# A change to a kernel

A Trainium2 kernel in raw Bass. Each change is traced through the code before it is run; then its result is given, and at the end why.

## The inputs

From the reference program:

~~~python
D_MODEL = 1024
BATCH = 1
SEQ = 1024
DEPTH = 1
ML_HEADS = 4
ML_HEAD_DIM = 64
ML_WIDTH = ML_HEADS * ML_HEAD_DIM
ML_CHUNK = 64
LRU_WIDTH = 256
LRU_BLOCKS = 4
LRU_BLOCK_DIM = LRU_WIDTH // LRU_BLOCKS
CONV_WIDTH = 4
LRU_C = 8.0
MLA_HEADS = 8
MLA_NOPE = 64
MLA_ROPE = 32
MLA_V = 64
MLA_WIDTH = MLA_HEADS * MLA_V
Q_LORA = 256
KV_LORA = 128
ROPE_THETA = 10000.0
Q_BLOCK = 128
MIX_WIDTH = ML_WIDTH + LRU_WIDTH + MLA_WIDTH
N_GROUPS = 4
EXPERTS_PER_GROUP = 8
N_EXPERTS = N_GROUPS * EXPERTS_PER_GROUP
TOP_K = 2
D_EXPERT = 256
EPS = 1e-6
SPLIT_SIZES = (ML_WIDTH, ML_WIDTH, ML_WIDTH, ML_WIDTH, ML_HEADS, ML_HEADS,
               LRU_WIDTH, LRU_WIDTH,
               Q_LORA, KV_LORA, MLA_ROPE)
N_IN = int(sum(SPLIT_SIZES))
SPLIT_POINTS = [int(v) for v in np.cumsum(SPLIT_SIZES)[:-1]]
kernel_name = "hybrid_mlstm_rglru_mla_hmoe"
~~~

The reference program's inputs, by name, type and shape:

~~~text
x: float32 [1, 1024, 1024]
norm1_g: float32 [1, 1024]
w_in: float32 [1, 1024, 1960]
ml_i_bias: float32 [1, 4]
ml_f_bias: float32 [1, 4]
ml_norm_g: float32 [1, 256]
conv_w: float32 [1, 4, 256]
conv_b: float32 [1, 256]
lru_w_r: float32 [1, 4, 64, 64]
lru_b_r: float32 [1, 256]
lru_w_i: float32 [1, 4, 64, 64]
lru_b_i: float32 [1, 256]
lru_lambda: float32 [1, 256]
lru_norm_g: float32 [1, 256]
q_norm_g: float32 [1, 256]
w_uq: float32 [1, 256, 768]
kv_norm_g: float32 [1, 128]
w_ukv: float32 [1, 128, 1024]
mla_norm_g: float32 [1, 512]
w_out: float32 [1, 1024, 1024]
norm2_g: float32 [1, 1024]
w_group: float32 [1, 1024, 4]
b_group: float32 [1, 4]
w_expert: float32 [1, 1024, 32]
b_expert: float32 [1, 32]
w_gate: float32 [1, 32, 1024, 256]
w_up: float32 [1, 32, 1024, 256]
w_down: float32 [1, 32, 256, 1024]
final_norm_g: float32 [1024]
~~~

## The kernel

This version passes the check below. Parts that the changes do not touch are left out, as marked.

~~~python
from contextlib import ExitStack
import numpy as np
import concourse.bass as bass
from concourse import mybir
F32 = mybir.dt.float32
BF16 = mybir.dt.bfloat16
I32 = mybir.dt.int32
ALU = mybir.AluOpType
ACT = mybir.ActivationFunctionType
AX = mybir.AxisListType
P = 128
D = 1024
S = 1024
NT = S // P
KD = D // P
MLH, MLD = 4, 64
MLW = MLH * MLD
VA = MLD + 1
LRU = 256
CONV = 4
H, NOPE, ROPE, VD = 8, 64, 32, 64
QK = NOPE + ROPE
# ... lines 23 to 36 left out
NOVER = 2 * S // P - 1
# ... lines 38 to 41 left out
def build(nc, t):
    ctx = ExitStack()
    with ctx:
        def sb(name, cols, dt=F32, parts=P):
            return ctx.enter_context(nc.sbuf_tensor(name, [parts, cols], dt))
        def sem(name):
            return ctx.enter_context(nc.semaphore(name))
        mem = sb("mem", 45696)
        def at(a, n, parts=P, p0=0):
            return mem[p0:p0 + parts, a:a + n]
# ... lines 52 to 55 left out
        VAUG = at(R2 + 2048, 2080).rearrange("p (i h n) -> p i h n", i=NT, h=MLH)
        OTOK = at(R2 + 4128, 2048).rearrange("p (i n) -> p i n", i=NT)
# ... lines 58 to 60 left out
        CKVT = at(R3 + 2048, 1024)
        KPT = at(R3 + 3072, 1024)
        R4 = R3 + 4096
        RXP = at(R4, 2 * (S + 3)).rearrange("p (m n) -> p m n", m=2)
        RG = at(R4 + 2054, 2048).rearrange("p (m n) -> p m n", m=2)
        R5 = R4 + 4102
        XB = [at(R5 + 1024 * j, 1024) for j in range(3)]
        CQR = [at(R5 + 3072 + N_LAT * j, N_LAT) for j in range(2)]
# ... lines 69 to 88 stand in the diff
        PTB = [at(R3 + 2048 + 512 * j, 512) for j in range(4)]
        W_OUT = at(R2, 8192).rearrange("p (k n) -> p k n", k=KD)
        X2 = at(8192, 8192).rearrange("p (i n) -> p i n", i=NT)
        XR = [at(R4 + 2054 + 1024 * j, 1024) for j in range(2)]
        YAT = [at(R5 + 512 * j, 512) for j in range(2)]
        G2B = at(R5 + 1024, 1024)
# ... lines 95 to 112 left out
        ONES = sb("ones", P)
        CMASK = sb("cmask", P)
        TMASK = sb("tmask", P)
# ... lines 116 to 121 left out
        GML = sb("gml", MLW)
        GMLA = sb("gmla", H * VD)
        GLRU = sb("glru", 2)
        CW = sb("cw", 2 * CONV)
        CB = sb("cb", 2)
        BR = sb("br", 2)
        BI = sb("bi", 2)
# ... lines 129 to 134 left out
        EPSC = sb("epsc", 1)
# ... lines 136 to 140 left out
        RTMP = sb("rtmp", 4 * H * 16)
        SPT = sb("spt", 16)
        COL = sb("col", NT * 16)
        DEC = sb("dec", 8, parts=MLH)
# ... lines 145 to 151 stand in the diff
        LG = sb("lg", NT * 36)
        RB = sb("rb", 24 * NT)
# ... lines 154 to 161 left out
        IDXC = [sb(f"idxc{j}", 1, I32) for j in range(2)]
        OVE = sb("ove", 32, I32, parts=1)
        ps = [ctx.enter_context(nc.psum_tensor(f"ps{b}", [P, 512], F32)) for b in range(8)]
        x2n_d = nc.dram_tensor("x2n_rows", [S, D], F32, kind="Internal").ap()
# ... lines 166 to 175 left out
        hnt_ps, hnt_act, hnt_dve = sem("hnt_ps"), sem("hnt_act"), sem("hnt_dve")
        proj_ps, proj_act = sem("proj_ps"), sem("proj_act")
        lat_rstd, lat_ready, krp_ready = sem("lat_rstd"), sem("lat_ready"), sem("krp_ready")
        latt_ps, latt_sb = sem("latt_ps"), sem("latt_sb")
# ... lines 180 to 182 left out
        cols_ps, cols_sb = sem("cols_ps"), sem("cols_sb")
        ktm_ps, ktm_sb = sem("ktm_ps"), sem("ktm_sb")
        lam_s, lam_done = sem("lam_s"), sem("lam_done")
        conv_done, lgate_ps, lgate_sb = sem("conv_done"), sem("lgate_ps"), sem("lgate_sb")
        gelu_arg, gelu_sig, gelu_done = sem("gelu_arg"), sem("gelu_sig"), sem("gelu_done")
        lru_a, lru_ratio, lru_root = sem("lru_a"), sem("lru_ratio"), sem("lru_root")
        yr_sq, yr_ps, yr_rstd, yr_done = sem("yr_sq"), sem("yr_ps"), sem("yr_rstd"), sem("yr_done")
# ... lines 190 to 198 stand in the diff
        wout_in, g2_in = sem("wout_in"), sem("g2_in")
        xr_in = [sem(f"xr_in{j}") for j in range(2)]
# ... lines 201 to 208 left out
        pool_waits, zero_set, zero_out = sem("pool_waits"), sem("zero_set"), sem("zero_out")
# ... lines 210 to 220 left out
        STEPS, PROJ = [], []
        def step(kind, a, b=0):
            STEPS.append((kind, a, b))
            if kind in "TF":
                PROJ.append((kind, a, b))
# ... lines 226 to 231 left out
        for i in range(4):
            step("T", i, 1)
            step("T", i, 2)
            if i >= 1:
                step("latent", i - 1)
        step("turn", 4)
        for m in range(6):
            step("F", 0, m)
            if m == 0:
                step("latent", 3)
        for i in range(4, NT):
            if i + 1 < NT:
                step("turn", i + 1)
            for b in range(3):
# ... lines 246 to 254 stand in the diff
        T_COLS = ((C_MK, 512), (C_MO, MLW + 8), (C_CQ, N_LAT))
        F_COLS = (C_MQ, C_MQ + P, C_RX, C_RX + P, C_RG, C_RG + P)
        def job(kind, a, b):
            return PROJ.index((kind, a, b))
# ... lines 259 to 261 left out
            def link(ins):
                count[0] += 1
                ins.then_inc(chain, 1)
                eng.wait_ge(chain, count[0])
            return link
        ORDER = list(reversed(range(NT)))
        ATT = [(i, h) for i in ORDER for h in range(H)]
# ... lines 269 to 277 left out
        def _(sp):
            def load_x(i):
                if i >= 3:
                    sp.wait_ge(hnt_ps, 2 * (i - 2))
# ... lines 282 to 295 left out
                load_x(i)
            sp.wait_ge(zero_set, 1)
# ... lines 298 to 308 stand in the diff
            sp.dma_start(G2B, t["norm2_g"].rearrange("l d -> (l d)").partition_broadcast(P)).then_inc(g2_in, 16)
            for j, i in enumerate(ORDER):
# ... lines 311 to 333 left out
            sp.sem_inc(y_out[0], 16)
            sp.sem_inc(y_out[1], 16)
# ... lines 336 to 360 left out
        def _(pe):
            def turn(out, in_, n=P):
                return pe.transpose(out, in_, IDENT[0:n, 0:n])
            pe.wait_ge(masks_set, 7)
            def norm1_turn(i):
                pe.wait_ge(hn_ready, i + 1)
                for h in range(2):
# ... lines 368 to 372 left out
                    ins.then_inc(hnt_ps, 1)
            def proj(n):
                kind, a, b = PROJ[n]
                bank = ps[4 + n % 4]
                if n >= 4:
                    pe.wait_ge(proj_act, n - 3)
# ... lines 379 to 381 left out
                for k in range(KD):
                    if k == 0:
                        pe.wait_ge(win_in[b if kind == "T" else 3], 16 if kind == "T" else 32)
# ... lines 385 to 391 left out
                ins.then_inc(proj_ps, 1)
            def latent_turn(i):
                pe.wait_ge(lat_ready, i + 1)
                pe.wait_ge(krp_ready, i + 1)
                if i >= 1:
                    pe.wait_ge(latt_sb, i)
# ... lines 398 to 400 left out
                turn(ps[2][0:QK, 3 * P:4 * P], KRP[i % 2]).then_inc(latt_ps, 1)
# ... lines 402 to 412 left out
            pe.wait_ge(latt_sb, NT)
            pe.wait_ge(proj_act, NPROJ)
# ... lines 415 to 428 left out
            for f in range(2):
                pe.wait_ge(conv_done, f + 1)
                for g in range(2):
                    for half in range(2):
                        if j < 4:
                            pe.wait_ge(ktm_sb, j + 1)
                        else:
                            pe.wait_ge(lgate_sb, j - 3)
                        pe.matmul(ps[4 + j % 4][:, :], BD[:, (2 * g + f) * P:(2 * g + f + 1) * P],
                                  LT[f][0][:, half * 512:(half + 1) * 512], start=True, stop=True).then_inc(lgate_ps, 1)
                        j += 1
            pe.wait_ge(rows_done, 5)
            for half in range(2):
                for q in range(4):
                    i = 4 * half + q
                    ins = turn(ps[half][:, q * P:(q + 1) * P], ROWS4[:, i * P:(i + 1) * P])
                ins.then_inc(cols_ps, 1)
            for h in range(MLH):
                ins = pe.matmul(ps[2][:, h * NT:(h + 1) * NT], SEL[:, h * P:(h + 1) * P], DEC[:, :], start=True, stop=True)
# ... lines 448 to 453 stand in the diff
                    pe.wait_ge(pw_ready, c)
                for h in range(MLH):
                    ins = pe.matmul(ps[0][:, h * P:(h + 1) * P], SEL[:, h * P:(h + 1) * P],
                                    ROW_A[:, c * P:(c + 1) * P], start=True, stop=True)
                ins.then_inc(db_ps, 1)
                for par in range(2):
                    for m in range(2):
                        r = slice(64 * par, 64 * par + 64)
# ... lines 462 to 468 stand in the diff
                for par in range(2):
                    for m in range(2):
                        r = slice(64 * par, 64 * par + 64)
                        ins = pe.matmul(ps[4 + par][:, m * VA:(m + 1) * VA], MQT[r, m, c * P:(c + 1) * P],
                                        CST[r, m * VA:(m + 1) * VA], start=True, stop=True)
# ... lines 474 to 523 stand in the diff
                for b in range(2):
                    for k in range(2):
                        ins = pe.matmul(ps[4 + b][:, 0:384], CQT[:, k, i * P:(i + 1) * P],
                                        W_UQ[:, k, b * 384:(b + 1) * 384], start=(k == 0), stop=(k == 1))
                ins.then_inc(q_ps, 1)
            def q_turn(i):
                pe.wait_ge(q_rope, i + 1)
                for b in range(2):
                    if i >= 1:
                        pe.wait_ge(qt_act if b == 0 else qt_dve, i)
                    for q in range(4):
                        ins = turn(ps[6 + b][0:QK, q * P:(q + 1) * P], QTOK[i % 2][:, 4 * b + q, :])
                    ins.then_inc(qt_ps, 1)
            q_proj(0)
            for i in range(NT):
# ... lines 539 to 544 stand in the diff
                    pe.wait_ge(p_ready, n - 1)
                L = (i + 1) * P
                for b in range((L + 511) // 512):
                    w = min(512, L - 512 * b)
                    ins = pe.matmul(ps[2 * (n % 2) + b][:, 0:w], QT[0:QK, i, h, :],
                                    KT[0:QK, h, 512 * b:512 * b + w], start=True, stop=True)
# ... lines 551 to 573 left out
            pe.wait_ge(kv_sb, 24)
            pe.wait_ge(kr_sb, 1)
            pe.wait_ge(qt_act, NT)
# ... lines 577 to 647 left out
            turn(ps[2][:, 0:NBLK], IDR[:, :], NBLK).then_inc(ids_ps, 1)
# ... lines 649 to 697 left out
        def _(act):
# ... lines 699 to 706 left out
            with nc.allow_non_contiguous_dma(reason="small columns"):
# ... lines 708 to 713 left out
                for f in range(2):
                    act.dma_start(CW[:, f * CONV:(f + 1) * CONV], t["conv_w"][0, :, f * P:(f + 1) * P].rearrange("j p -> p j")).then_inc(const_in, 16)
                act.dma_start(CB[:, :], colw(t["conv_b"])).then_inc(const_in, 16)
# ... lines 717 to 719 left out
                act.dma_start(GLRU[:, :], colw(t["lru_norm_g"])).then_inc(const_in, 16)
                act.dma_start(GML[:, :], row(t["ml_norm_g"])).then_inc(const_in, 16)
# ... lines 722 to 734 left out
            def norm1_stats(i):
# ... lines 736 to 738 left out
                act.activation(ST1[:, NT + i:NT + i + 1], ST1[:, NT + i:NT + i + 1], ACT.Exp, scale=-0.5).then_inc(x_rstd, 1)
            def norm1_evac(i):
                act.wait_ge(hnt_ps, 2 * i + 1)
                act.activation(HNT[:, 0:4, i * P:(i + 1) * P], ps[0][:, :].rearrange("p (k n) -> p k n", k=4),
                               ACT.Copy).then_inc(hnt_act, 1)
            def proj_evac(n):
                kind, a, b = PROJ[n]
                bank = ps[4 + n % 4]
                act.wait_ge(proj_ps, n + 1)
                if kind == "F":
# ... lines 749 to 751 left out
                    act.activation(dst, bank[:, :], ACT.Copy).then_inc(proj_act, 1)
                elif b == 0:
                    act.activation(KTOK[:, a, :], bank[:, 0:MLW], ACT.Copy, scale=MLD ** -0.5)
                    act.activation(VAUG[:, a, :, 0:MLD], bank[:, MLW:512].rearrange("p (h n) -> p h n", h=MLH), ACT.Copy).then_inc(proj_act, 1)
                elif b == 1:
                    act.activation(GATES[:, a * 8:a * 8 + 8], bank[:, MLW:MLW + 8], ACT.Copy)
                    act.activation(OTOK[:, a, :], bank[:, 0:MLW], ACT.Exp, scale=-1.0).then_inc(proj_act, 1)
                else:
                    if a >= 2:
                        act.wait_ge(latt_ps, a - 1)
                    act.activation(CQR[a % 2], bank[:, 0:N_LAT], ACT.Copy).then_inc(proj_act, 1)
                    act.wait_ge(proj_act, n + 1)
# ... lines 764 to 769 left out
                    act.activation(ST2[:, o:o + 2], ST2[:, o:o + 2], ACT.Exp, scale=-0.5).then_inc(lat_rstd, 1)
            def latent_evac(i):
# ... lines 772 to 775 left out
                act.activation(KPT[0:QK, s], ps[2][0:QK, 3 * P:4 * P], ACT.Copy).then_inc(latt_sb, 1)
# ... lines 777 to 790 left out
            for kind, dst, bias in ((0, ROW_I, BGI), (1, ROW_F, BGF)):
                for half in range(2):
                    act.wait_ge(gate_ps, 2 * kind + half + 1)
                    act.activation(dst[:, half * 512:(half + 1) * 512], ps[2 * kind + half][0:MLH, :], ACT.Identity,
                                   bias=bias[:, :]).then_inc(gate_rows, 1)
# ... lines 796 to 798 left out
            act.activation(ROW_T, ROW_T, ACT.Ln, bias=ONEC[0:MLH, :]).then_inc(lf_t, 1)
            for j in range(4):
                act.wait_ge(ktm_ps, j + 1)
                m, half = j // 2, j % 2
                act.activation(KTM[:, m, half * 512:(half + 1) * 512], ps[4 + j][:, :], ACT.Copy).then_inc(ktm_sb, 1)
            act.wait_ge(lam_s, 1)
            act.activation(SPT[:, 2:4], SPT[:, 0:2], ACT.Exp, scale=-1.0).then_inc(lam_s, 1)
            act.wait_ge(rows_pre, 1)
            act.activation(ROWS4[32:32 + MLH, :], ROW_T, ACT.Exp).then_inc(rows_done, 1)
            act.activation(ROWS4[64:64 + MLH, :], ROW_T2, ACT.Exp).then_inc(rows_done, 1)
            act.activation(ROWS4[96:96 + MLH, :], ROW_M, ACT.Exp, scale=-1.0).then_inc(rows_done, 1)
            act.activation(DEC[:, :], MPV[:, :], ACT.Exp).then_inc(rows_done, 1)
            act.wait_ge(lam_done, 1)
            for f in range(2):
                XC, R, IV, T, D1 = LT[f]
                act.wait_ge(gelu_arg, f + 1)
                act.activation(D1, T, ACT.Sigmoid, scale=GELU_S).then_inc(gelu_sig, 1)
                for g in range(2):
                    for half in range(2):
                        j = 4 * f + 2 * g + half
                        act.wait_ge(lgate_ps, j + 1)
                        act.activation((R, IV)[g][:, half * 512:(half + 1) * 512], ps[4 + j % 4][:, :], ACT.Sigmoid,
                                       bias=(BR, BI)[g][:, f:f + 1]).then_inc(lgate_sb, 1)
                act.wait_ge(lgate_sb, 4 * f + 4)
                act.wait_ge(gelu_done, f + 1)
                act.activation(T, R, ACT.Tanh, scale=SPT[:, 8 + f:9 + f]).then_inc(lru_a, 1)
                act.wait_ge(lru_a, 2 * f + 1)
                act.activation(R, R, ACT.Exp, scale=SPT[:, 10 + f:11 + f]).then_inc(lru_a, 1)
            for f in range(2):
# ... lines 828 to 885 stand in the diff
                act.wait_ge(s_max, n + 1)
                if n >= 2:
                    act.wait_ge(pt_ps, G0[n - 1])
                for b in range((L + 511) // 512):
                    w = min(512, L - 512 * b)
                    ins = act.activation(PB[n % 2][:, 512 * b:512 * b + w], ps[2 * (n % 2) + b][:, 0:w], ACT.Exp,
                                         bias=NMX[:, n:n + 1],
                                         accum_out=(RSM if b == 0 else RIN)[:, n:n + 1])
                ins.then_inc(p_ready, 1)
            def probs_evac(n):
                i, h = ATT[n]
                for gg in range(G0[n], G0[n + 1]):
                    if gg % 2 == 0:
# ... lines 899 to 902 left out
                        act.activation(PTB[gg % 4][:, 0:w], ps[4][:, 0:w], ACT.Copy).then_inc(pt_act, 1)
            def between(n):
                for t, off in due(n):
                    i = ORDER[t]
                    if off == DUE["sumsq"]:
                        act.wait_ge(pv_sb, H * (t + 1))
                        link(act.activation(JUNK[:, 0:H * VD], YA[:, i, :], ACT.Square, accum_out=ST1[:, i:i + 1]))
                        link(act.activation(ST1[:, NT + i:NT + i + 1], ST1[:, i:i + 1], ACT.Ln, bias=EPSC[:, :], scale=1.0 / (H * VD)))
                        act.activation(ST2[:, i:i + 1], ST1[:, NT + i:NT + i + 1], ACT.Exp, scale=-0.5).then_inc(ya_rstd, 1)
                    if off == DUE["turn"]:
                        act.wait_ge(yat_ps, t + 1)
                        act.activation(YAT[t % 2], ps[7][:, :], ACT.Copy).then_inc(yat_sb, 1)
                    if off == DUE["sumsq2"]:
# ... lines 916 to 918 left out
                        act.activation(ST2[:, NT + i:NT + i + 1], ST1[:, NT + i:NT + i + 1], ACT.Exp, scale=-0.5).then_inc(x2_rstd, 1)
# ... lines 920 to 926 left out
            for j in range(NT):
# ... lines 928 to 930 left out
                act.activation(X2NT[j % 2][:, 0:4, :], ps[2 * (j % 2)][:, :].rearrange("p (k n) -> p k n", k=4), ACT.Copy).then_inc(x2nt_act, 1)
            act.wait_ge(rt_a, 1)
            act.activation(RB[:, 8 * NT:12 * NT], RB[:, 4 * NT:8 * NT], ACT.Exp).then_inc(rt_b, 1)
            act.wait_ge(rt_a, 2)
            act.activation(RB[:, 13 * NT:14 * NT], RB[:, 12 * NT:13 * NT], ACT.Exp).then_inc(rt_b, 1)
            act.wait_ge(idx_ready, 1)
            def rows_evac(u, done):
                act.wait_ge(xgt_ps, done)
                act.activation(XGT[u][:, 0:4, :], ps[0][:, :].rearrange("p (k n) -> p k n", k=4), ACT.Copy).then_inc(xgt_act, 1)
# ... lines 940 to 943 left out
            def y_evac(done):
                act.wait_ge(y_ps, done)
                act.activation(YB[0], ps[6][:, :], ACT.Copy).then_inc(y_act, 1)
            act.sem_inc(xgt_act, 1)
            act.sem_inc(y_act, 1)
# ... lines 949 to 966 left out
            for i in range(NT):
                act.wait_ge(f_sum, i + 1)
                link(act.activation(JUNK[:, :], X2[:, i, :], ACT.Square, accum_out=ST1[:, i:i + 1]))
                link(act.activation(ST1[:, NT + i:NT + i + 1], ST1[:, i:i + 1], ACT.Ln, bias=EPSC[:, :], scale=1.0 / D))
                act.activation(ST2[:, i:i + 1], ST1[:, NT + i:NT + i + 1], ACT.Exp, scale=-0.5).then_inc(f_rstd, 1)
        @block.vector
        def _(dve):
            link = chained(dve, dve_chain)
            dve.memset(EPSC[:, :], EPS).then_inc(masks_set, 1)
            dve.memset(ONEC[:, :], 1.0).then_inc(masks_set, 1)
            dve.memset(VAUG[:, :, :, MLD:], 1.0)
            dve.memset(RXP[:, :, 0:3], 0.0)
            dve.memset(CST[:, :], 0.0).then_inc(state_ready, 1)
            def norm1_apply(i):
                dve.wait_ge(x_rstd, i + 1)
                dve.wait_ge(x_in[i % 3], 16 * (i // 3 + 1))
                dve.scalar_tensor_tensor(XB[i % 3], XB[i % 3], ST1[:, NT + i:NT + i + 1], GB[:, :], ALU.mult, ALU.mult).then_inc(hn_ready, 1)
# ... lines 984 to 989 stand in the diff
                o = 2 * NT + 2 * i
                dve.scalar_tensor_tensor(c[:, 0:QL], c[:, 0:QL], ST2[:, o:o + 1], GQ[:, 0:QL], ALU.mult, ALU.mult)
# ... lines 992 to 995 left out
            for kind, a, b in STEPS:
                if kind == "turn":
# ... lines 998 to 1003 stand in the diff
                    tile_evac(a)
            link(dve.tensor_scalar(SPT[:, 4:6], LAM[:, :], -1.0, None, ALU.mult))
# ... lines 1006 to 1009 left out
            link(dve.reciprocal(w, w))
# ... lines 1011 to 1016 left out
            link(dve.tensor_tensor(acc, acc, w, ALU.mult))
            link(dve.tensor_scalar(acc, acc, 2.0, None, ALU.mult))
# ... lines 1019 to 1024 stand in the diff
            link(dve.scalar_tensor_tensor(ROW_LF, ROW_F, 0.0, ROW_T, ALU.min, ALU.subtract))
            dve.tensor_tensor_scan(ROW_B, ROW_RS, ROW_LF, 0.0, ALU.mult, ALU.add)
            link(dve.tensor_tensor_scan(ROW_M, ROW_LF, ROW_I, 0.0, ALU.add, ALU.max))
            link(dve.tensor_tensor(ROW_A, ROW_B, ROW_M, ALU.subtract))
            dve.tensor_tensor(ROWS4[0:MLH, :], ROW_I, ROW_B, ALU.subtract).then_inc(rows_done, 1)
            chunks = lambda r: r.rearrange("p (c n) -> p c n", c=NT)
            dve.memset(MPV[:, 0:1], 0.0)
            link(dve.tensor_copy(MPV[:, 1:NT].unsqueeze(2), chunks(ROW_M)[:, 0:NT - 1, P - 1:P]))
            dve.wait_ge(rows_done, 1)
# ... lines 1034 to 1052 stand in the diff
                for q in range(4):
                    ins = dve.tensor_copy(col[:, 4 * half + q], ps[half][:, q * P:(q + 1) * P].rearrange("p (k n) -> p k n", k=4)[:, :, 0:MLH])
                ins.then_inc(cols_sb, 1)
            dve.wait_ge(cols_ps, 3)
            dve.tensor_copy(DECB[:, :], ps[2][:, 0:MLH * NT]).then_inc(cols_sb, 1)
            dve.wait_ge(cols_sb, 3)
            def lru(f):
                XC, R, IV, T, D1 = LT[f]
                dve.wait_ge(lru_a, 2 * f + 2)
                link(dve.tensor_scalar(D1, T, 1.0, None, ALU.add))
                link(dve.reciprocal(D1, D1))
                dve.scalar_tensor_tensor(T, T, 2.0, D1, ALU.mult, ALU.mult).then_inc(lru_ratio, 1)
                link(dve.tensor_tensor(IV, IV, XC, ALU.mult))
                dve.wait_ge(lru_root, f + 1)
                link(dve.tensor_tensor(IV, IV, T, ALU.mult))
                link(dve.tensor_tensor_scan(XC, R, IV, 0.0, ALU.mult, ALU.add))
                link(dve.tensor_tensor(RXP[:, f, 3:3 + S], XC, RG[:, f, :], ALU.mult))
# ... lines 1070 to 1088 stand in the diff
                    par, m = h % 2, h // 2
                    r = slice(64 * par, 64 * par + 64)
                    cs = CST[r, m * VA:(m + 1) * VA]
# ... lines 1092 to 1119 stand in the diff
                i, h = ATT[n]
                L = (i + 1) * P
                dve.wait_ge(s_ps, n + 1)
# ... lines 1123 to 1126 left out
                for b in range(nb):
                    w = min(512, L - 512 * b)
                    dst = (NMX if b == 0 else RIN)[:, n:n + 1]
                    ins = dve.tensor_reduce(dst, ps[2 * (n % 2) + b][:, 0:w], AX.X, ALU.max, negate=True)
# ... lines 1131 to 1292 left out
            dve.sem_inc(xgt_dve, 1)
            dve.sem_inc(y_dve, 1)
            dve.sem_inc(h_ready, 1)
# ... lines 1296 to 1328 left out
        def _(pool):
# ... lines 1330 to 1360 left out
            for i in range(NT):
                pool.wait_ge(proj_act, job("T", i, 2) + 1)
# ... lines 1363 to 1372 left out
                pool.tensor_tensor(KRP[i % 2][:, NOPE + 16:QK], c, d, ALU.add).then_inc(krp_ready, 1)
                pool.wait_ge(krp_ready, i + 1)
            pool.wait_ge(proj_ps, NPROJ)
# ... lines 1376 to 1378 left out
            pool.wait_ge(proj_act, NPROJ)
            for f in range(2):
                XC, R, IV, T, D1 = LT[f]
                g = RG[:, f, :]
                link(pool.tensor_tensor(T, g, g, ALU.mult))
                link(pool.tensor_scalar(T, T, GELU_A, 1.0, ALU.mult, ALU.add))
                pool.tensor_tensor(T, T, g, ALU.mult).then_inc(gelu_arg, 1)
# ... lines 1386 to 1403 stand in the diff
                t1, t2 = q[:, :, NOPE:NOPE + 16], q[:, :, NOPE + 16:QK]
                cs = COS[:, i * 16:(i + 1) * 16].unsqueeze(1).broadcast_to([P, H, 16])
                sn = SIN[:, i * 16:(i + 1) * 16].unsqueeze(1).broadcast_to([P, H, 16])
                a, b, c, d = (RTMP[:, w * 128:(w + 1) * 128].rearrange("p (h n) -> p h n", h=H) for w in range(4))
# ... lines 1408 to 1422 left out
            pool.wait_ge(yr_done, 1)
# ... lines 1424 to 1430 left out
            def stand():
                pool.sem_inc(pool_waits, 1)
            def gather(u, col, done):
                pool.tensor_copy(IDXC[u][:, :], col).then_inc(list_ready, 1)
                pool.wait_ge(list_ready, done)
                stand()
                col = IDXC[u][:, :]
                pool.indirect_dma_start(XG[u], None, x2n_d, bass.IndirectOffsetOnAxis(ap=col, axis=0),
                                        bounds_check=S - 1, oob_is_err=False).then_inc(xg_in[u], 16)
# ... lines 1440 to 1481 left out
~~~

## The check

Each version is built for the chip and then run in the instruction-level simulator with its race detector on. The run must end, and the outputs must be finite and agree with the reference within bounds. A version can fail by a data race, a semaphore race, a deadlock, NaN or inf, wrong values, a read of memory that it has not written, or a refusal by the build. The simulator fills memory that was never written with NaN and refuses most reads of bytes that still belong to an earlier tile.

## Change 1, to the kernel above

~~~diff
--- before.py
+++ after.py
@@ -69,20 +69,21 @@
         KRP = [at(R5 + 3072 + 2 * N_LAT + QK * j, QK) for j in range(2)]
         ZERO = at(R5 + 4186, 512)
         ROW_F, ROW_I, ROW_LF, ROW_B, ROW_M, ROW_T, ROW_RS = (at(1024 * j, 1024, MLH) for j in range(7))
-        LT = [[at(7168 + 5120 * f + 1024 * j, 1024) for j in range(5)] for f in range(2)]
+        LT = [[at(R5 + 1024 * f, 1024)] + [at(8192 + 5120 * f + 1024 * j, 1024) for j in range(4)] for f in range(2)]
         ROWS4 = at(17408, 1024)
-        ROW_A = at(18432, 1024, MLH)
+        ROW_A = at(12288, 1024, MLH)
         ROW_T2 = at(19456, 1024, MLH)
         KTM = at(20480, 2048).rearrange("p (m n) -> p m n", m=2)
-        DSB, WSB, PWB = (at(512 * j, MLH * P) for j in range(3))
-        KSB, SQB = at(1536, MLW), at(1792, MLW)
-        INT, NUM = at(2048, MLH * VA), at(2308, MLH * VA)
+        DSB, WSB, PWB = ([at(8192 + 1024 * q + 512 * j, MLH * P) for j in range(2)] for q in range(3))
+        KSB = [at(11264 + 256 * j, MLW) for j in range(2)]
+        INT, NUM = ([at(13312 + 520 * q + 260 * j, MLH * VA) for j in range(2)] for q in range(2))
+        SQ = at(8192, 2048)
         KT = at(0, 8192).rearrange("p (h n) -> p h n", h=H)
         QT = at(8192, 8192).rearrange("p (i h n) -> p i h n", i=NT, h=H)
         V = at(16384, 4096).rearrange("p (i h n) -> p i h n", i=NT, h=H)
         YA = at(20480, 4096).rearrange("p (i n) -> p i n", i=NT)
         W_UQ = at(R5, 1536).rearrange("p (k n) -> p k n", k=2)
-        W_UKV = at(R5 + 1536, 1024).rearrange("p (h n) -> p h n", h=H)
+        W_UKV = at(22528, 1024).rearrange("p (h n) -> p h n", h=H)
         YM = at(R5 + 2560, 2048).rearrange("p (m n) -> p m n", m=2)
         QTOK = [at(R4 + 2054 + 768 * j, 768).rearrange("p (h n) -> p h n", h=H) for j in range(2)]
         PB = [at(R3 + 1024 * j, 1024) for j in range(2)]
@@ -145,7 +146,8 @@
         MPV = sb("mpv", 8, parts=MLH)
         DECB = sb("decb", MLH * NT)
         CST = sb("cst", 2 * VA)
-        DEN = sb("den", 16)
+        DEN = sb("den", MLH)
+        MSS = sb("mss", 3 * NT * MLH)
         NMX = sb("nmx", 64)
         RSM = sb("rsm", 64)
         RIN = sb("rin", 64)
@@ -190,9 +192,10 @@
         db_ps, d_ready, w_ready = sem("db_ps"), sem("d_ready"), sem("w_ready")
         st_ps, pw_ready, ks_ready = sem("st_ps"), sem("pw_ready"), sem("ks_ready")
         inter_ps, inter_sb, upd_ps, state_ready = sem("inter_ps"), sem("inter_sb"), sem("upd_ps"), sem("state_ready")
-        intra_ps, num_ready, mh_ss, mh_rstd, ymt_ready = (sem(n) for n in ("intra_ps", "num_ready", "mh_ss", "mh_rstd", "ymt_ready"))
+        intra_ps, num_ready, mh_sq, mh_ss, mh_rstd, ymt_ready, h_done = (sem(n) for n in (
+            "intra_ps", "num_ready", "mh_sq", "mh_ss", "mh_rstd", "ymt_ready", "h_done"))
         ym_ps, ym_sb = sem("ym_ps"), sem("ym_sb")
-        wu_in, kv_ps, kv_sb, kr_sb = sem("wu_in"), sem("kv_ps"), sem("kv_sb"), sem("kr_sb")
+        wu_in, wuq_in, kv_ps, kv_sb, kr_sb = sem("wu_in"), sem("wuq_in"), sem("kv_ps"), sem("kv_sb"), sem("kr_sb")
         q_ps, q_sb, q_rope, qt_ps, qt_act, qt_dve = (sem(n) for n in ("q_ps", "q_sb", "q_rope", "qt_ps", "qt_act", "qt_dve"))
         s_ps, s_max, p_ready = sem("s_ps"), sem("s_max"), sem("p_ready")
         pt_ps, pt_act, pt_dve, pv_ps, pv_sb = sem("pt_ps"), sem("pt_act"), sem("pt_dve"), sem("pv_ps"), sem("pv_sb")
@@ -246,9 +249,9 @@
                 step("T", i, b)
             if i >= 5:
                 step("latent", i - 1)
-        step("F", 1, 0)
+        step("F", 1, 2)
         step("latent", NT - 1)
-        for m in range(1, 6):
+        for m in (3, 4, 5, 0, 1):
             step("F", 1, m)
         NPROJ = len(PROJ)
         W_PIECES = (((C_MK, 512),), ((C_MO, MLW + 8),), ((C_CQ, N_LAT),), ((C_MQ, 256), (C_RX, 512)))
@@ -298,11 +301,12 @@
             for b in range(NMAIN, NBLK):
                 sp.dma_start(y_d[b * CAP:(b + 1) * CAP, :].rearrange("p (q n) -> p q n", q=2),
                              ZERO.unsqueeze(1).broadcast_to([P, 2, 512])).then_inc(zero_out, 16)
-            sp.wait_ge(hnt_ps, 2 * NT)
-            sp.dma_start(W_UQ, t["w_uq"][0].rearrange("(k p) n -> p k n", p=P)).then_inc(wu_in, 16)
+            sp.wait_ge(proj_ps, NPROJ)
             sp.dma_start(W_UKV, t["w_ukv"][0].rearrange("p (h n) -> p h n", h=H)).then_inc(wu_in, 16)
-            sp.wait_ge(ym_sb, NT)
+            sp.wait_ge(yr_sq, 2)
+            sp.dma_start(W_UQ, t["w_uq"][0].rearrange("(k p) n -> p k n", p=P)).then_inc(wuq_in, 16)
             sp.wait_ge(upd_ps, NT)
+            sp.wait_ge(ym_ps, 4)
             sp.dma_start(W_OUT, t["w_out"][0].rearrange("(k p) n -> p k n", p=P)).then_inc(wout_in, 16)
             sp.wait_ge(kv_ps, 24)
             sp.wait_ge(qt_ps, 2 * NT)
@@ -448,6 +452,13 @@
             ins.then_inc(cols_ps, 1)
             pe.wait_ge(cols_sb, 3)
             pe.wait_ge(lgate_sb, 8)
+            pe.wait_ge(yr_sq, 2)
+            for half in range(2):
+                for f in range(2):
+                    ins = pe.matmul(ps[half][:, :], ONES[:, :], LT[f][3][:, half * 512:(half + 1) * 512],
+                                    start=(f == 0), stop=(f == 1))
+                ins.then_inc(yr_ps, 1)
+            pe.wait_ge(yr_rstd, 2)
             def chunk_front(c):
                 if c >= 1:
                     pe.wait_ge(d_ready, c)
@@ -462,7 +473,7 @@
                         ins = pe.matmul(ps[1 + par][:, m * P:(m + 1) * P], KTM[r, m, c * P:(c + 1) * P],
                                         MQT[r, m, c * P:(c + 1) * P], start=True, stop=True)
                 ins.then_inc(st_ps, 1)
-            def chunk_back(c):
+            def chunk_state(c):
                 pe.wait_ge(state_ready, c + 1)
                 if c >= 1:
                     pe.wait_ge(inter_sb, c)
@@ -474,50 +485,41 @@
                 ins.then_inc(inter_ps, 1)
                 pe.wait_ge(ks_ready, c + 1)
                 for m in range(2):
-                    ins = pe.matmul(ps[6][:, m * 2 * VA:(m + 1) * 2 * VA], KSB[:, m * P:(m + 1) * P],
+                    ins = pe.matmul(ps[6][:, m * 2 * VA:(m + 1) * 2 * VA], KSB[c % 2][:, m * P:(m + 1) * P],
                                     VAUG[:, c, 2 * m:2 * m + 2, :], start=True, stop=True)
                 ins.then_inc(upd_ps, 1)
+            def chunk_intra(c):
                 pe.wait_ge(pw_ready, c + 1)
                 if c >= 1:
                     pe.wait_ge(num_ready, c)
                 for h in range(MLH):
-                    ins = pe.matmul(ps[3][:, h * VA:(h + 1) * VA], PWB[:, h * P:(h + 1) * P], VAUG[:, c, h, :],
+                    ins = pe.matmul(ps[3][:, h * VA:(h + 1) * VA], PWB[c % 2][:, h * P:(h + 1) * P], VAUG[:, c, h, :],
                                     start=True, stop=True)
                 ins.then_inc(intra_ps, 1)
-            def chunk_turn(c):
-                pe.wait_ge(ymt_ready, c + 1)
-                if c >= 1:
-                    pe.wait_ge(ym_sb, c)
-                for m in range(2):
-                    ins = turn(ps[7][:, m * P:(m + 1) * P], NUM[:, m * P:(m + 1) * P])
-                ins.then_inc(ym_ps, 1)
-            pe.wait_ge(ktm_sb, 4)
+            def kv_proj(j):
+                pe.wait_ge(kv_sb, j) if j >= 1 else pe.wait_ge(ktm_sb, 4)
+                if j < 16:
+                    h, half = j // 2, j % 2
+                    ins = pe.matmul(ps[7][0:NOPE, :], W_UKV[:, h, 0:NOPE], CKVT[:, half * 512:(half + 1) * 512], start=True, stop=True)
+                else:
+                    i = j - 16
+                    ins = pe.matmul(ps[7][:, :], CKVT[:, i * P:(i + 1) * P], W_UKV[:, :, NOPE:], start=True, stop=True)
+                ins.then_inc(kv_ps, 1)
+            pe.wait_ge(wu_in, 16)
+            chunk_front(0)
             for c in range(NT):
-                chunk_front(c)
-                chunk_back(c)
-                chunk_turn(c)
-            pe.wait_ge(yr_sq, 2)
-            for half in range(2):
-                for f in range(2):
-                    ins = pe.matmul(ps[half][:, :], ONES[:, :], LT[f][3][:, half * 512:(half + 1) * 512],
-                                    start=(f == 0), stop=(f == 1))
-                ins.then_inc(yr_ps, 1)
-            pe.wait_ge(wu_in, 32)
-            pe.wait_ge(yr_rstd, 2)
-            pe.wait_ge(ym_sb, NT)
-            j = 0
-            for h in range(H):
-                for half in range(2):
-                    if j >= 4:
-                        pe.wait_ge(kv_sb, j - 3)
-                    pe.matmul(ps[j % 4][0:NOPE, :], W_UKV[:, h, 0:NOPE], CKVT[:, half * 512:(half + 1) * 512],
-                              start=True, stop=True).then_inc(kv_ps, 1)
-                    j += 1
-            for i in range(NT):
-                pe.wait_ge(kv_sb, j - 3)
-                pe.matmul(ps[j % 4][:, :], CKVT[:, i * P:(i + 1) * P], W_UKV[:, :, NOPE:],
-                          start=True, stop=True).then_inc(kv_ps, 1)
-                j += 1
+                chunk_state(c)
+                kv_proj(3 * c)
+                if c + 1 < NT:
+                    chunk_front(c + 1)
+                kv_proj(3 * c + 1)
+                chunk_intra(c)
+                kv_proj(3 * c + 2)
+            pe.wait_ge(num_ready, NT)
+            pe.wait_ge(inter_sb, NT)
+            pe.wait_ge(state_ready, NT + 1)
+            pe.wait_ge(kv_sb, 24)
+            pe.wait_ge(wuq_in, 16)
             def q_proj(i):
                 if i >= 1:
                     pe.wait_ge(q_sb, i)
@@ -539,6 +541,13 @@
                 if i + 1 < NT:
                     q_proj(i + 1)
                 q_turn(i)
+            pe.wait_ge(ymt_ready, 1)
+            for m in range(2):
+                for half in range(2):
+                    for q in range(4):
+                        ins = turn(ps[2 * m + half][:, q * P:(q + 1) * P], OTOK[:, 4 * half + q, m * P:(m + 1) * P])
+                    ins.then_inc(ym_ps, 1)
+            pe.wait_ge(ym_sb, 4)
             def scores(n):
                 i, h = ATT[n]
                 if n >= 2:
@@ -828,58 +837,73 @@
                 act.wait_ge(lru_ratio, f + 1)
                 act.activation(LT[f][3], LT[f][3], ACT.Sqrt).then_inc(lru_root, 1)
             exp_and_ln()
-            act.wait_ge(cols_sb, 3)
-            act.wait_ge(zero_out, 16 * NOVER)
-            col = COL[:, :].rearrange("p (i k h) -> p i k h", i=NT, k=4)
-            for c in range(NT):
-                act.wait_ge(d_ready, c + 1)
-                if c >= 1:
-                    act.wait_ge(pw_ready, c)
-                for h in range(MLH):
-                    ins = act.activation(WSB[:, h * P:(h + 1) * P], DSB[:, h * P:(h + 1) * P], ACT.Exp,
-                                         bias=col[:, c, 0, h:h + 1])
-                ins.then_inc(w_ready, 1)
-                act.wait_ge(inter_ps, c + 1)
-                if c >= 1:
-                    act.wait_ge(num_ready, c)
-                for h in range(MLH):
-                    ins = act.activation(INT[:, h * VA:(h + 1) * VA], ps[4 + h % 2][:, (h // 2) * VA:(h // 2 + 1) * VA],
-                                         ACT.Copy, scale=col[:, c, 1, h:h + 1])
-                ins.then_inc(inter_sb, 1)
-                act.wait_ge(mh_ss, c + 1)
-                link(act.activation(DEN[:, 8:12], DEN[:, 4:8], ACT.Ln, bias=EPSC[:, :], scale=1.0 / MLD))
-                act.activation(DEN[:, 12:16], DEN[:, 8:12], ACT.Exp, scale=-0.5).then_inc(mh_rstd, 1)
-                act.wait_ge(ym_ps, c + 1)
-                act.activation(YM[:, :, c * P:(c + 1) * P], ps[7][:, 0:2 * P].rearrange("p (m n) -> p m n", m=2),
-                               ACT.Copy).then_inc(ym_sb, 1)
             R = LT[0][1]
-            act.wait_ge(yr_sq, 2)
             for half in range(2):
                 s = slice(half * 512, (half + 1) * 512)
                 act.wait_ge(yr_ps, half + 1)
                 link(act.activation(R[:, s], ps[half][:, :], ACT.Ln, bias=EPSC[:, :], scale=1.0 / LRU))
                 act.activation(R[:, s], R[:, s], ACT.Exp, scale=-0.5).then_inc(yr_rstd, 1)
-            for j in range(24):
+            act.wait_ge(cols_sb, 3)
+            act.wait_ge(yr_done, 1)
+            col = COL[:, :].rearrange("p (i k h) -> p i k h", i=NT, k=4)
+            def weights(c):
+                act.wait_ge(d_ready, c + 1)
+                if c >= 2:
+                    act.wait_ge(pw_ready, c - 1)
+                for h in range(MLH):
+                    ins = act.activation(WSB[c % 2][:, h * P:(h + 1) * P], DSB[c % 2][:, h * P:(h + 1) * P], ACT.Exp,
+                                         bias=col[:, c, 0, h:h + 1])
+                ins.then_inc(w_ready, 1)
+            def kv_evac(j):
                 act.wait_ge(kv_ps, j + 1)
-                if j == 0:
-                    act.wait_ge(yr_done, 1)
                 if j < 16:
                     h, half = j // 2, j % 2
-                    act.activation(KT[0:NOPE, h, half * 512:(half + 1) * 512], ps[j % 4][0:NOPE, :], ACT.Copy).then_inc(kv_sb, 1)
+                    act.activation(KT[0:NOPE, h, half * 512:(half + 1) * 512], ps[7][0:NOPE, :], ACT.Copy).then_inc(kv_sb, 1)
                 else:
-                    act.activation(V[:, j - 16].rearrange("p h n -> p (h n)"), ps[j % 4][:, :], ACT.Copy).then_inc(kv_sb, 1)
-            for i in range(NT):
+                    act.activation(V[:, j - 16].rearrange("p h n -> p (h n)"), ps[7][:, :], ACT.Copy).then_inc(kv_sb, 1)
+            weights(0)
+            for c in range(NT):
+                act.wait_ge(inter_ps, c + 1)
+                if c >= 2:
+                    act.wait_ge(num_ready, c - 1)
+                for h in range(MLH):
+                    ins = act.activation(INT[c % 2][:, h * VA:(h + 1) * VA], ps[4 + h % 2][:, (h // 2) * VA:(h // 2 + 1) * VA],
+                                         ACT.Copy, scale=col[:, c, 1, h:h + 1])
+                ins.then_inc(inter_sb, 1)
+                kv_evac(3 * c)
+                if c + 1 < NT:
+                    weights(c + 1)
+                kv_evac(3 * c + 1)
+                kv_evac(3 * c + 2)
+            act.wait_ge(h_done, NT)
+            act.wait_ge(pw_ready, NT)
+            act.wait_ge(intra_ps, NT)
+            act.activation(SQ, OTOK.rearrange("p i n -> p (i n)"), ACT.Square).then_inc(mh_sq, 1)
+            def q_evac(i):
                 act.wait_ge(q_ps, i + 1)
                 if i >= 2:
                     act.wait_ge(qt_ps, 2 * (i - 1))
                 for b in range(2):
                     ins = act.activation(QTOK[i % 2][:, 4 * b:4 * b + 4, :], ps[4 + b][:, 0:384].rearrange("p (h n) -> p h n", h=4), ACT.Copy, scale=SCALE)
                 ins.then_inc(q_sb, 1)
-                if i >= 1:
-                    act.wait_ge(qt_ps, 2 * i - 1)
-                    act.activation(QT[0:QK, i - 1, 0:4, :], ps[6][0:QK, :].rearrange("p (h n) -> p h n", h=4), ACT.Copy).then_inc(qt_act, 1)
-            act.wait_ge(qt_ps, 2 * NT - 1)
-            act.activation(QT[0:QK, NT - 1, 0:4, :], ps[6][0:QK, :].rearrange("p (h n) -> p h n", h=4), ACT.Copy).then_inc(qt_act, 1)
+            def qt_evac(i):
+                act.wait_ge(qt_ps, 2 * i + 1)
+                act.activation(QT[0:QK, i, 0:4, :], ps[6][0:QK, :].rearrange("p (h n) -> p h n", h=4), ACT.Copy).then_inc(qt_act, 1)
+            act.wait_ge(yr_done, 1)
+            q_evac(0)
+            act.wait_ge(mh_ss, 1)
+            n = NT * MLH
+            link(act.activation(MSS[:, n:2 * n], MSS[:, 0:n], ACT.Ln, bias=EPSC[:, :], scale=1.0 / MLD))
+            act.activation(MSS[:, 2 * n:3 * n], MSS[:, n:2 * n], ACT.Exp, scale=-0.5).then_inc(mh_rstd, 1)
+            for i in range(1, NT):
+                q_evac(i)
+                qt_evac(i - 1)
+            qt_evac(NT - 1)
+            act.wait_ge(zero_out, 16 * NOVER)
+            for j in range(4):
+                m, half = j // 2, j % 2
+                act.wait_ge(ym_ps, j + 1)
+                act.activation(YM[:, m, half * 512:(half + 1) * 512], ps[j][:, :], ACT.Copy).then_inc(ym_sb, 1)
             def probs(n):
                 i, h = ATT[n]
                 L = (i + 1) * P
@@ -984,6 +1008,22 @@
             def norm1_evac(i):
                 dve.wait_ge(hnt_ps, 2 * i + 2)
                 dve.tensor_copy(HNT[:, 4:8, i * P:(i + 1) * P], ps[1][:, :].rearrange("p (k n) -> p k n", k=4)).then_inc(hnt_dve, 1)
+            def output_gate(i):
+                dve.wait_ge(proj_act, job("T", i, 1) + 1)
+                o = OTOK[:, i, :]
+                link(dve.tensor_scalar(o, o, 1.0, None, ALU.add))
+                dve.reciprocal(o, o)
+            def conv(f):
+                dve.wait_ge(proj_act, job("F", 1, 2 + f) + 1)
+                dve.wait_ge(hnt_ps, 2 * NT)
+                XC = LT[f][0]
+                link(dve.tensor_scalar(XC, RXP[:, f, 3:3 + S], CW[:, f * CONV + 3:f * CONV + 4], CB[:, f:f + 1], ALU.mult, ALU.add))
+                for j in range(CONV - 1):
+                    ins = dve.scalar_tensor_tensor(XC, RXP[:, f, j:j + S], CW[:, f * CONV + j:f * CONV + j + 1], XC, ALU.mult, ALU.add)
+                    if j < CONV - 2:
+                        link(ins)
+                    else:
+                        ins.then_inc(conv_done, 1)
             def tile_evac(i):
                 dve.wait_ge(lat_rstd, i + 1)
                 c = CQR[i % 2]
@@ -998,6 +1038,8 @@
                     norm1_evac(a)
                     if a + 2 < NT:
                         norm1_apply(a + 2)
+                elif kind == "T" and b == 1:
+                    output_gate(a)
                 elif kind == "T" and b == 2:
                     if a == 0:
                         dve.wait_ge(const_in, 16 * NC_)
@@ -1019,6 +1061,8 @@
             link(dve.scalar_tensor_tensor(acc, SPT[:, 4:6], 0.0, acc, ALU.max, ALU.add))
             link(dve.tensor_scalar(SPT[:, 8:10], acc, LRU_C, None, ALU.mult))
             dve.tensor_scalar(SPT[:, 10:12], SPT[:, 8:10], -1.0, None, ALU.mult).then_inc(lam_done, 1)
+            conv(0)
+            conv(1)
             dve.wait_ge(gate_rows, 4)
             dve.wait_ge(lf_t, 1)
             dve.wait_ge(rs_set, 3)
@@ -1034,19 +1078,6 @@
             dve.tensor_tensor(chunks(ROW_T), chunks(ROW_A), MPV[:, :].unsqueeze(2).broadcast_to([MLH, NT, P]), ALU.add)
             link(dve.tensor_tensor(chunks(ROW_T2), chunks(ROWS4[0:MLH, :]), chunks(ROW_A)[:, :, P - 1:P].broadcast_to([MLH, NT, P]), ALU.add))
             dve.tensor_tensor(MPV[:, :].unsqueeze(2), MPV[:, :].unsqueeze(2), chunks(ROW_A)[:, :, P - 1:P], ALU.add).then_inc(rows_pre, 1)
-            dve.wait_ge(proj_act, NPROJ)
-            for f in range(2):
-                XC = LT[f][0]
-                link(dve.tensor_scalar(XC, RXP[:, f, 3:3 + S], CW[:, f * CONV + 3:f * CONV + 4], CB[:, f:f + 1], ALU.mult, ALU.add))
-                for j in range(CONV - 1):
-                    ins = dve.scalar_tensor_tensor(XC, RXP[:, f, j:j + S], CW[:, f * CONV + j:f * CONV + j + 1], XC, ALU.mult, ALU.add)
-                    if j < CONV - 2:
-                        link(ins)
-                    else:
-                        ins.then_inc(conv_done, 1)
-            o = OTOK.rearrange("p i n -> p (i n)")
-            link(dve.tensor_scalar(o, o, 1.0, None, ALU.add))
-            link(dve.reciprocal(o, o))
             col = COL[:, :].rearrange("p (i k h) -> p i k h", i=NT, k=4)
             for half in range(2):
                 dve.wait_ge(cols_ps, half + 1)
@@ -1070,19 +1101,28 @@
                 dve.tensor_tensor(T, RXP[:, f, 3:3 + S], RXP[:, f, 3:3 + S], ALU.mult).then_inc(yr_sq, 1)
             lru(0)
             lru(1)
+            dve.wait_ge(yr_rstd, 2)
+            for f in range(2):
+                ins = dve.scalar_tensor_tensor(RXP[:, f, 3:3 + S], RXP[:, f, 3:3 + S], GLRU[:, f:f + 1], LT[0][1], ALU.mult, ALU.mult)
+            ins.then_inc(yr_done, 1)
             heads = lambda a, n: a.rearrange("p (h n) -> p h n", n=n)
-            for c in range(NT):
+            def decay_args(c):
                 dve.wait_ge(db_ps, c + 1)
-                if c >= 1:
-                    dve.wait_ge(w_ready, c)
-                dve.tensor_tensor(heads(DSB, P), heads(ps[0][:, :], P), TMASK[:, :].unsqueeze(1).broadcast_to([P, MLH, P]), ALU.add).then_inc(d_ready, 1)
+                if c >= 2:
+                    dve.wait_ge(w_ready, c - 1)
+                dve.tensor_tensor(heads(DSB[c % 2], P), heads(ps[0][:, :], P), TMASK[:, :].unsqueeze(1).broadcast_to([P, MLH, P]), ALU.add).then_inc(d_ready, 1)
+            def weigh(c):
                 dve.wait_ge(st_ps, c + 1)
                 dve.wait_ge(w_ready, c + 1)
-                if c >= 1:
-                    dve.wait_ge(intra_ps, c)
+                if c >= 2:
+                    dve.wait_ge(intra_ps, c - 1)
                 for par in range(2):
-                    ins = dve.tensor_tensor(heads(PWB, P)[:, par::2, :], heads(ps[1 + par][:, 0:2 * P], P), heads(WSB, P)[:, par::2, :], ALU.mult)
+                    ins = dve.tensor_tensor(heads(PWB[c % 2], P)[:, par::2, :], heads(ps[1 + par][:, 0:2 * P], P), heads(WSB[c % 2], P)[:, par::2, :], ALU.mult)
                 ins.then_inc(pw_ready, 1)
+            dve.wait_ge(yr_done, 1)
+            decay_args(0)
+            weigh(0)
+            for c in range(NT):
                 dve.wait_ge(upd_ps, c + 1)
                 dve.wait_ge(inter_ps, c + 1)
                 for h in range(MLH):
@@ -1092,28 +1132,31 @@
                     ins = dve.scalar_tensor_tensor(cs, cs, DECB[r, h * NT + c:h * NT + c + 1],
                                                    ps[6][r, (2 * m + par) * VA:(2 * m + par + 1) * VA], ALU.mult, ALU.add)
                 ins.then_inc(state_ready, 1)
+                if c + 1 < NT:
+                    decay_args(c + 1)
                 dve.wait_ge(intra_ps, c + 1)
                 dve.wait_ge(inter_sb, c + 1)
-                if c >= 1:
-                    dve.wait_ge(ym_ps, c)
-                dve.tensor_tensor(NUM, ps[3][:, 0:MLH * VA], INT, ALU.add).then_inc(num_ready, 1)
+                dve.tensor_tensor(NUM[c % 2], ps[3][:, 0:MLH * VA], INT[c % 2], ALU.add).then_inc(num_ready, 1)
                 dve.wait_ge(num_ready, c + 1)
-                num = heads(NUM, VA)
-                link(dve.scalar_tensor_tensor(DEN[:, 0:4].unsqueeze(2), num[:, :, MLD:VA], -1.0, num[:, :, MLD:VA], ALU.mult, ALU.max))
-                link(dve.tensor_tensor(DEN[:, 0:4], DEN[:, 0:4], col[:, c, 3, :], ALU.max))
-                link(dve.reciprocal(DEN[:, 0:4], DEN[:, 0:4]))
-                link(dve.tensor_tensor(heads(SQB, MLD), num[:, :, 0:MLD], DEN[:, 0:4].unsqueeze(2).broadcast_to([P, MLH, MLD]), ALU.mult))
-                link(dve.tensor_tensor(SQB, SQB, OTOK[:, c, :], ALU.mult))
-                link(dve.tensor_tensor(NUM[:, 0:MLW], SQB, SQB, ALU.mult))
-                dve.tensor_reduce(DEN[:, 4:8], heads(NUM[:, 0:MLW], MLD), AX.X, ALU.add).then_inc(mh_ss, 1)
-                dve.wait_ge(mh_rstd, c + 1)
-                link(dve.tensor_tensor(heads(SQB, MLD), heads(SQB, MLD), DEN[:, 12:16].unsqueeze(2).broadcast_to([P, MLH, MLD]), ALU.mult))
-                dve.tensor_tensor(NUM[:, 0:MLW], SQB, GML[:, :], ALU.mult).then_inc(ymt_ready, 1)
-            dve.wait_ge(yr_rstd, 2)
-            for f in range(2):
-                ins = dve.scalar_tensor_tensor(RXP[:, f, 3:3 + S], RXP[:, f, 3:3 + S], GLRU[:, f:f + 1], LT[0][1], ALU.mult, ALU.mult)
-            ins.then_inc(yr_done, 1)
+                num = heads(NUM[c % 2], VA)
+                h4 = heads(OTOK[:, c, :], MLD)
+                dve.tensor_tensor(h4, h4, num[:, :, 0:MLD], ALU.mult)
+                link(dve.scalar_tensor_tensor(DEN[:, :].unsqueeze(2), num[:, :, MLD:VA], -1.0, num[:, :, MLD:VA], ALU.mult, ALU.max))
+                link(dve.tensor_tensor(DEN[:, :], DEN[:, :], col[:, c, 3, :], ALU.max))
+                link(dve.reciprocal(DEN[:, :], DEN[:, :]))
+                dve.tensor_tensor(h4, h4, DEN[:, :].unsqueeze(2).broadcast_to([P, MLH, MLD]), ALU.mult).then_inc(h_done, 1)
+                if c + 1 < NT:
+                    weigh(c + 1)
+            n = NT * MLH
+            groups = OTOK.rearrange("p i (h n) -> p (i h) n", n=MLD)
+            dve.wait_ge(mh_sq, 1)
+            dve.tensor_reduce(MSS[:, 0:n], SQ.rearrange("p (q n) -> p q n", n=MLD), AX.X, ALU.add).then_inc(mh_ss, 1)
             for i in range(NT):
+                if i == 0:
+                    dve.wait_ge(mh_rstd, 1)
+                    link(dve.tensor_tensor(groups, groups, MSS[:, 2 * n:3 * n].unsqueeze(2).broadcast_to([P, n, MLD]), ALU.mult))
+                if i == 1:
+                    dve.tensor_tensor(OTOK, OTOK, GML[:, :].unsqueeze(1).broadcast_to([P, NT, MLW]), ALU.mult).then_inc(ymt_ready, 1)
                 dve.wait_ge(qt_ps, 2 * i + 2)
                 dve.tensor_copy(QT[0:QK, i, 4:8, :], ps[7][0:QK, :].rearrange("p (h n) -> p h n", h=4)).then_inc(qt_dve, 1)
             def row_max(n):
@@ -1386,18 +1429,20 @@
             for f in range(2):
                 pool.wait_ge(gelu_sig, f + 1)
                 pool.tensor_tensor(RG[:, f, :], RG[:, f, :], LT[f][4], ALU.mult).then_inc(gelu_done, 1)
+            pool.wait_ge(latt_sb, NT)
+            pool.wait_ge(gelu_done, 2)
+            pool.tensor_copy(KT[NOPE:QK, :, :], KPT[NOPE:QK, :].unsqueeze(1).broadcast_to([ROPE, H, S])).then_inc(kr_sb, 1)
+            pool.wait_ge(kr_sb, 1)
             pool.wait_ge(cols_sb, 3)
             col = COL[:, :].rearrange("p (i k h) -> p i k h", i=NT, k=4)
             for c in range(NT):
-                if c >= 1:
-                    pool.wait_ge(upd_ps, c)
-                pool.tensor_tensor(KSB.rearrange("p (h n) -> p h n", h=MLH),
+                if c >= 2:
+                    pool.wait_ge(upd_ps, c - 1)
+                if c == 0:
+                    pool.wait_ge(yr_done, 1)
+                pool.tensor_tensor(KSB[c % 2].rearrange("p (h n) -> p h n", h=MLH),
                                    KTOK[:, c, :].rearrange("p (h n) -> p h n", h=MLH),
                                    col[:, c, 2, :].unsqueeze(2).broadcast_to([P, MLH, MLD]), ALU.mult).then_inc(ks_ready, 1)
-            pool.wait_ge(latt_sb, NT)
-            pool.wait_ge(yr_done, 1)
-            pool.tensor_copy(KT[NOPE:QK, :, :], KPT[NOPE:QK, :].unsqueeze(1).broadcast_to([ROPE, H, S])).then_inc(kr_sb, 1)
-            pool.wait_ge(kr_sb, 1)
             for i in range(NT):
                 pool.wait_ge(q_sb, i + 1)
                 q = QTOK[i % 2]
~~~

### Trace

1. The hunks in order.
- Layout: `LT[f][0]` moves to R5+1024f, the other LT buffers to 8192+, `ROW_A` to 12288. DSB, WSB, PWB, KSB, INT and NUM become pairs, SQ is new, `W_UKV` moves to 22528.
- `DEN` shrinks to 4 columns; `MSS` (96) is new.
- Semaphores `mh_sq`, `h_done`, `wuq_in` are new.
- The F(1,·) jobs are reordered to 2,3,4,5,0,1.
- SP loads W_UKV, W_UQ and W_OUT under new waits.
- PE: the RMS sum moves ahead of the chunks; chunk stages are split, with 24 kv projections through bank 7 among them; the eight-tile turn goes to banks 0-3 after the q loop.
- ACT follows the same order.
- DVE: output gate and conv move early, `yr_done` moves early, chunks are software-pipelined, the norm is batched.
- Pool: the KT rope copy moves ahead of the KSB loop.

2. Bases. ZERO ends at R5+4698; if it ends `mem` (45696), R5=40998, R4=36896, R3=32800. The definition of R2 is left out; R2=24576 would fit. Extra SBUF is 84 columns, 336 bytes. The full total cannot be formed.

3. Job reorder. Does any consumer depend on position? `job(...)` uses `PROJ.index`, and PE and ACT both read `PROJ[n]`. `conv(f)` waits for `job("F", 1, 2 + f) + 1`; the half-0 jobs come earlier, so both RXP halves are written. The exact destination lines 749-751 are left out.

4. Conv writes XC over XB[0] and XB[1]. `dve.wait_ge(hnt_ps, 2 * NT)` means every transpose of XB has finished, and ACT's statistics read came before `x_rstd`, which DVE awaited. CW and CB are covered by the `const_in` wait at T(0,2). Closed.

5. The removed `dve.wait_ge(proj_act, NPROJ)`. What else did it guard? RG is read in lru after `lru_a`, which follows `gelu_done` from Pool, which waited for NPROJ. ROW_A at 12288 overwrites old projection weights, but follows `gate_rows` 4; the PE's gate work follows `pe.wait_ge(proj_act, NPROJ)`. OTOK is gated tile by tile after `job("T", i, 1) + 1`. The unlinked reciprocal there is followed by linked DVE instructions whose waits cover it; the Trainium skill warns that a same-engine read after write needs such a wait.

6. Can `output_gate(i)` block the projection pipeline? At T(i,1) PE needs at most the latent turn of tile i-2, whose `tile_evac` DVE issued at T(i-2,2). `norm1_apply` ran two tiles ahead. No cycle.

7. LT ranges: f=0 R,IV,T,D1 = 8192..12288; ROW_A 12288..13312; f=1 13312..17408; ROWS4 from 17408. They are disjoint. KT at 0..8192 no longer touches LT.

8. Pool's early copy writes KT partitions 64..95, columns 0..8191. The ROW buffers there hold partitions 0..3 only, and W_IN was finished by NPROJ. ACT writes partitions 0..63. Disjoint.

9. RMS sum. PE waits for `cols_sb` 3 (banks 0,1 evacuated) and `yr_sq` 2, then writes banks 0 and 1. ACT writes R (8192..9216) after `yr_ps`; the last reader of R, the lru(0) scan, precedes `yr_sq`. DVE multiplies after `yr_rstd` 2. PE also waits for that before `chunk_front(0)` reuses bank 0. `act.wait_ge(yr_done, 1)`, DVE's own wait and Pool's at c=0 protect R and its neighbours from DSB, WSB, INT and KSB. PWB covers T, read by PE's ones matmuls, but `st_ps` comes later on PE.

10. Chunk trip c=0. PE: front(0), inter into 4/5 with `state_ready` 1, update after `ks_ready` 1, kv 0. DVE: decay_args(0), weigh(0) after `w_ready` 1, `pw_ready`=1, state update, `state_ready`=2, decay_args(1) waiting for `db_ps` 2. PE front(1) needs `d_ready` 1 and `pw_ready` 1, both present. ACT: weights(0), inter_sb 1, kv_evac(0), weights(1) on `d_ready` 2. kv_proj(1) needs `kv_sb` 1: present. intra(0), kv_proj(2) needs `kv_sb` 2, produced after weights(1). DVE then reaches NUM and weigh(1). No cycle.

11. Middle trip c=4. Slot 0 of each pair but NUM, which DVE alone uses: DSB waits for `w_ready` 3 (weights 2 done); WSB `pw_ready` 3; PWB `intra_ps` 3; KSB `upd_ps` 3; INT `num_ready` 3. Each counts chunk 2. Bank 3 waits for `num_ready` 4, bank 6 for `state_ready` 5, bank 7 for `kv_sb` 12. Exact.

12. Last trip c=7: no front, kv 21, 22, 23; V index 7. 3·8=24 matches. V (16384..20480) is written from j=16, c=5, over D1 and ROWS4, whose readers ended before `cols_sb` 3 or `yr_sq`. KTM and ROW_A are outside KT and V. W_UKV (22528..23552) lies above KTM, loaded after `proj_ps` NPROJ; `wu_in` 16 matches its single DMA. YA overlaps it only in attention, after `kv_sb` 24.

13. Is W_UQ safe over XC? Its DMA waits for `yr_sq` 2. In each lru the XC×RG product is linked before that increment, and PE's gate matmuls precede `lru_a`. PE waits for `wuq_in` 16.

14. Chunk arithmetic: `h4 *= num`, then the reciprocal denominator, then `h4 *= DEN`: the same product as before. The first, unlinked multiply precedes three links, so the last reads finished data. DEN's next write follows DVE's wait on the next `num_ready`.

15. Batched norm. ACT squares OTOK after `h_done` 8 into SQ (DSB and WSB); `pw_ready` 8 frees WSB. MSS is 32+32+32=96. DVE reduces [P,32,64]; ACT gives `mh_rstd`; DVE multiplies, linked, then GML at i=1. Could QT overwrite SQ early? ACT's qt_evac(0) follows `mh_ss` 1; DVE's own QT copy follows its linked multiply. Other QT overlays (PWB, KSB, ROW_A, INT, NUM and what is left of the LT buffers) have finished readers by `h_done` and by PE order; the Trainium skill says matmuls complete in program order.

16. q loop. Does ACT's wait for `mh_ss` between q_evac(0) and q_evac(1) stall? DVE needs only `mh_sq`, already sent; no cycle. Banks 4,5 are free by `inter_sb` 8, bank 6 by `state_ready` 9, bank 7 by `kv_sb` 24.

17. Turns. `ym_ps` order (m, half) equals bank 2m+half and ACT's j. Banks 0-2 are free by `pw_ready` 8, bank 3 by `num_ready` 8. YM overwrites ZERO after `zero_out` 16·NOVER. `ym_sb` 4 precedes scores. W_OUT waits for `ym_ps` 4, after all PE reads of VAUG, MQT and OTOK; KTOK is released by `upd_ps` 8.

18. Weighing. No printed wait lacks its increments, and no reuse lacks a guard. A leftover reference to old counts in omitted lines is unproven. The riskiest access is QT and SQ over the chunk buffers, closed by `act.wait_ge(h_done, NT)`, `act.wait_ge(pw_ready, NT)` and `act.wait_ge(mh_ss, 1)`. The forecast is that the version will pass.

Verdict before the run: it passes the check (chance of passing: 85 in 100).

### Result

The version passed the check.

## Why change 1 passed

A near version failed with a data race:

~~~text
RaceCondition: Serialization hazard (Pool instruction with Q7 core 4 reading SBUF partitions 64-79 then Pool instruction with Q7 core 0 reading SBUF partitions 64-79): the earlier instruction is Pool instruction #86 and engine Pool is only synchronized with Pool instructions through #85 when the current instruction issues; two Q7 cores both reading, or both writing, the same 16 SBUF partitions at the same time can corrupt data and hang the Pool engine (seen on trn2 hardware). Make the Pool engine wait for the earlier instruction's completion before it issues the current one.
Earlier instruction:
[cut]
~~~

From that version to this one:

~~~diff
--- before.py
+++ after.py
@@ -193,6 +193,6 @@
         st_ps, pw_ready, ks_ready = sem("st_ps"), sem("pw_ready"), sem("ks_ready")
         inter_ps, inter_sb, upd_ps, state_ready = sem("inter_ps"), sem("inter_sb"), sem("upd_ps"), sem("state_ready")
-        intra_ps, num_ready, mh_read, mh_sq, mh_ss, mh_rstd, ymt_ready, h_done = (sem(n) for n in (
-            "intra_ps", "num_ready", "mh_read", "mh_sq", "mh_ss", "mh_rstd", "ymt_ready", "h_done"))
+        intra_ps, num_ready, mh_sq, mh_ss, mh_rstd, ymt_ready, h_done = (sem(n) for n in (
+            "intra_ps", "num_ready", "mh_sq", "mh_ss", "mh_rstd", "ymt_ready", "h_done"))
         ym_ps, ym_sb = sem("ym_ps"), sem("ym_sb")
         wu_in, wuq_in, kv_ps, kv_sb, kr_sb = sem("wu_in"), sem("wuq_in"), sem("kv_ps"), sem("kv_sb"), sem("kr_sb")
@@ -889,6 +889,4 @@
             def qt_evac(i):
                 act.wait_ge(qt_ps, 2 * i + 1)
-                if i == 0:
-                    act.wait_ge(mh_read, 1)
                 act.activation(QT[0:QK, i, 0:4, :], ps[6][0:QK, :].rearrange("p (h n) -> p h n", h=4), ACT.Copy).then_inc(qt_act, 1)
             act.wait_ge(yr_done, 1)
@@ -1154,5 +1152,4 @@
             dve.wait_ge(mh_sq, 1)
             dve.tensor_reduce(MSS[:, 0:n], SQ.rearrange("p (q n) -> p q n", n=MLD), AX.X, ALU.add).then_inc(mh_ss, 1)
-            dve.sem_inc(mh_read, 1)
             for i in range(NT):
                 if i == 0:
@@ -1434,5 +1431,7 @@
                 pool.tensor_tensor(RG[:, f, :], RG[:, f, :], LT[f][4], ALU.mult).then_inc(gelu_done, 1)
             pool.wait_ge(latt_sb, NT)
+            pool.wait_ge(gelu_done, 2)
             pool.tensor_copy(KT[NOPE:QK, :, :], KPT[NOPE:QK, :].unsqueeze(1).broadcast_to([ROPE, H, S])).then_inc(kr_sb, 1)
+            pool.wait_ge(kr_sb, 1)
             pool.wait_ge(cols_sb, 3)
             col = COL[:, :].rearrange("p (i k h) -> p i k h", i=NT, k=4)
~~~

The place that breaks most easily is Pool's rope copy, moved to sit between two groups of Pool instructions. `LT`, `RG` and `KSB` work starts at partition 0, so partitions 64-79 belong to core 4. The copy reads `KPT[NOPE:QK, :]`, starting at partition 64, so core 0 serves 64-79.

The deciding rule comes from the message: two Q7 cores both reading, or both writing, the same 16 partitions need a completion wait between them. The Trainium skill's GPSIMD reference adds that consecutive Pool instructions are no barrier between cores.

The near version had only `pool.wait_ge(latt_sb, NT)` before the copy, which does not order the gelu multiplies. Its message names core 4, then core 0, on 64-79. Pool knows the f=0 multiply to be complete: ACT issues the second `gelu_sig` only after `gelu_done` 1, and Pool waits for `gelu_sig` 2. That matches "through #85", so #86 is the f=1 multiply `pool.tensor_tensor(RG[:, f, :], RG[:, f, :], LT[f][4], ALU.mult)`, and the copy follows it. `pool.wait_ge(gelu_done, 2)` closes that pair.

The added `pool.wait_ge(kr_sb, 1)` closes the reverse pair, copy then first `KSB` multiply; its failure alone is not run.

In the kernel before the change, the copy stood after the `KSB` loop and after `pool.wait_ge(yr_done, 1)`. There `yr_done` followed DVE's last `upd_ps` wait, and hence all `ks_ready` increments; `kr_sb` was awaited afterwards.

On a chip. No chip run of this version is shown, and a pass in the simulator leaves that open.

The trace in hindsight. The forecast was right. Step 6 is false in one detail: in the printed `STEPS`, `latent` of tile 3 comes before T(4,1), so at i=4 the PE needs the latent turn of tile i-1, not at most i-2. DVE issued that tile's `tile_evac` at T(3,2), before `output_gate(4)`, so "No cycle" stands. The decisive place was step 8, which compared only addresses ("Disjoint") and never asked which Q7 core serves partitions 64-79; step 18 then named another access as the riskiest. Neither `pool.wait_ge(gelu_done, 2)` nor the copy's `kr_sb` wait was cited, so the pass was reached without closing the main risk. The slot counts of steps 10 to 12 and the overlays of steps 13 to 17 hold on recount. Step 2's R2, step 3's evacuation destinations and the omitted references in step 18 rested on left-out lines; the pass settles them for the simulator only.

To carry over. When a Pool instruction whose operand starts at a nonzero partition is moved next to Pool instructions starting at partition 0, check for a completion wait on each side, even if their addresses are disjoint.
